# A change to a kernel

A Trainium2 kernel in Tile. Each change is traced through the code before it is run; then its result is given, and at the end why.

## The inputs

From the reference program:

~~~python
D_MODEL = 2048
BATCH = 1
SEQ = 256
DEPTH = 1
GRID_W = 64
HEAD_DIM = 128
NA_HEADS = 4
NA_WIN_R = 8
NA_WIN_C = 16
DA_HEADS = 4
DA_QK_DIM = 64
DA_V_DIM = 2 * DA_QK_DIM
DA_BLOCK = 128
GDN_HEADS = 8
GDN_DK = 128
GDN_DV = 128
GDN_CONV = 5
GDN_CHUNK = 64
N_BRANCHES = 3
FFN_HIDDEN = (((8 * D_MODEL + 2) // 3 + 255) // 256) * 256
RMS_EPS = 1e-6
NA_W = NA_HEADS * HEAD_DIM
DA_QK_W = DA_HEADS * 2 * DA_QK_DIM
DA_V_W = DA_HEADS * DA_V_DIM
GDN_K_W = GDN_HEADS * GDN_DK
GDN_V_W = GDN_HEADS * GDN_DV
GDN_CONV_CH = 2 * GDN_K_W + GDN_V_W
IN_SIZES = (NA_W, NA_W, NA_W, DA_QK_W, DA_QK_W, DA_V_W, GDN_K_W, GDN_K_W, GDN_V_W, GDN_V_W, 2 * GDN_HEADS, 2 * GDN_HEADS)
IN_WIDTH = sum(IN_SIZES)
kernel_name = "hybrid_natten_diffattn_gdn_block"
_drawn_inputs = setup_inputs
def setup_inputs(seed: int = 0) -> dict:
    key = jax.random.key(seed)
    ks = jax.random.split(key, 32)
    f32 = jnp.float32
    L, D = DEPTH, D_MODEL
    def nrm(k, shape, scale):
        return jax.random.normal(k, shape, f32) * scale
    dt = jnp.exp(jax.random.uniform(ks[18], (L, 2, GDN_HEADS), f32, math.log(1e-3), math.log(1e-1)))
    return {
        "x": nrm(ks[0], (BATCH, SEQ, D), 1.0),
        "c": nrm(ks[1], (BATCH, D), 1.0),
        "ada_w": nrm(ks[2], (L, D, 6 * D), 0.5 * D ** -0.5),
        "ada_b": nrm(ks[3], (L, 6 * D), 0.02),
        "norm1_g": 1.0 + nrm(ks[4], (L, D), 0.02),
        "norm2_g": 1.0 + nrm(ks[5], (L, D), 0.02),
        "w_in": nrm(ks[6], (L, D, IN_WIDTH), D ** -0.5),
        "gate_w": nrm(ks[7], (L, D, N_BRANCHES * D), D ** -0.5),
        "gate_b": nrm(ks[8], (L, N_BRANCHES * D), 0.1),
        "na_qnorm_g": 1.0 + nrm(ks[9], (L, HEAD_DIM), 0.02),
        "na_knorm_g": 1.0 + nrm(ks[10], (L, HEAD_DIM), 0.02),
        "na_rpb": nrm(ks[11], (L, NA_HEADS, 2 * NA_WIN_R - 1, 2 * NA_WIN_C - 1), 0.1),
        "da_qnorm_g": 1.0 + nrm(ks[12], (L, DA_QK_DIM), 0.02),
        "da_knorm_g": 1.0 + nrm(ks[13], (L, DA_QK_DIM), 0.02),
        "da_lambda": nrm(ks[14], (L, 4, DA_QK_DIM), 0.1),
        "da_subln_g": 1.0 + nrm(ks[15], (L, DA_V_DIM), 0.02),
        "gdn_conv_w": nrm(ks[16], (L, GDN_CONV, GDN_CONV_CH), GDN_CONV ** -0.5),
        "gdn_a_log": jnp.log(jax.random.uniform(ks[17], (L, 2, GDN_HEADS), f32, 1.0, 16.0)),
        "gdn_dt_bias": dt + jnp.log(-jnp.expm1(-dt)),
        "gdn_norm_g": 1.0 + nrm(ks[19], (L, GDN_DV), 0.02),
        "w_branch_a": nrm(ks[20], (L, NA_W, D), NA_W ** -0.5),
        "w_branch_b": nrm(ks[21], (L, DA_V_W, D), DA_V_W ** -0.5),
        "w_branch_c": nrm(ks[22], (L, GDN_V_W, D), GDN_V_W ** -0.5),
        "w_out": nrm(ks[23], (L, D, D), D ** -0.5),
        "ffn_w1": nrm(ks[24], (L, D, FFN_HIDDEN), D ** -0.5),
        "ffn_w3": nrm(ks[25], (L, D, FFN_HIDDEN), D ** -0.5),
        "ffn_w2": nrm(ks[26], (L, FFN_HIDDEN, D), FFN_HIDDEN ** -0.5),
    }
def setup_inputs(seed=0):
    import zlib
    import numpy as np
    out = dict(_drawn_inputs(seed))
    spreads = {}
    factors = {'norm1_g': 8.0,
     'norm2_g': 8.0,
     'gate_b': 8.0,
     'na_qnorm_g': 8.0,
     'na_knorm_g': 8.0,
     'na_rpb': 8.0,
     'da_qnorm_g': 8.0,
     'da_knorm_g': 8.0,
     'da_lambda': 5.346,
     'da_subln_g': 8.0,
     'gdn_norm_g': 8.0}
    for name, (base, spread) in spreads.items():
        noise = np.random.default_rng([zlib.crc32(name.encode()), seed]).standard_normal(out[name].shape)
        drawn = base * np.exp(spread * noise) if base else spread * noise
        out[name] = jnp.asarray(drawn.astype(out[name].dtype))
    for name, factor in factors.items():
        out[name] = (out[name] * factor).astype(out[name].dtype)
    return out
~~~

## The kernel

This version passes the check below. Parts that the changes do not touch are left out, as marked.

~~~python
import numpy as np
import concourse.bass as bass
from concourse import mybir
F32 = mybir.dt.float32
F32R = mybir.dt.float32r
AF = mybir.ActivationFunctionType
ALU = mybir.AluOpType
AX = mybir.AxisListType
PSUM = bass.MemoryType.PSUM
P = 128
T = 256
D = 2048
# ... lines 13 to 31 stand in the diff
        res.append(list(range(k0, k0 + n)))
        k0 += n
    return res
def stream_plan():
    groups = []
    for s, ks in enumerate(slice_tiles()):
        for n in range(len(WIN_ORDER)):
            groups.append((("in", s, n), [("win", k, n) for k in ks]))
    for n in range(16):
        groups.append((("ga", n), [("gate", k, n) for k in range(16)]))
    for n in range(16):
        groups.append((("pa", n), [("wa", k, n) for k in range(4)]))
    for n in range(16):
        groups.append((("gb", n), [("gate", k, 16 + n) for k in range(16)]))
        groups.append((("pb", n), [("wb", k, n) for k in range(4)]))
    for n in range(16):
        groups.append((("gc", n), [("gate", k, 32 + n) for k in range(16)]))
    for n in range(16):
        groups.append((("pc", n), [("wc", k, n) for k in range(8)]))
    for n in range(16):
        groups.append((("out", n), [("wout", k, n) for k in range(16)]))
    for n in range(44):
        groups.append((("f1", n), [("w1", k, n) for k in range(16)]))
        groups.append((("f3", n), [("w3", k, n) for k in range(16)]))
    for n in range(16):
# ... lines 57 to 83 stand in the diff
        uid[0] += 1
        return "%s_%d" % (s, uid[0])
    def page(name, dt=F32, p=None):
        return (p or pgp).tile([P, 1024], dt, tag="pg", name=nm(name))
    def half(name, dt=F32):
        return hpp.tile([P, 512], dt, tag="hp", name=nm(name))
    def quarter(name):
        return mtp.tile([P, T], F32, tag="mt", name=nm(name))
    def psd():
        return ps.tile([P, 512], F32, tag="sd", name=nm("sd"))
    def pmm():
        return ps.tile([P, 512], F32, tag="mm", name=nm("mm"))
    def small(name, w, p=None):
        return (p or one).tile([P, w], F32, name=nm(name))
    mm, act, V = nc.tensor.matmul, nc.scalar.activation, nc.vector
    tt, stt, ts = V.tensor_tensor, V.scalar_tensor_tensor, V.tensor_scalar
    nosync = mybir.DependencyInfo(mybir.DependencyClass.NoSync, mybir.DependencyReason.DATA)
    phase = {"gate": None, "ins": []}
    def special(i):
        if phase["gate"] is not None:
            tc.add_manual_dep(i.ins, phase["gate"].ins.name, nosync, reason="table phase")
        phase["ins"].append(i)
        return i
    def new_phase(name):
        g = nc.scalar.preload_act_table_set(name)
        for i in phase["ins"]:
            tc.add_manual_dep(g.ins, i.ins.name, nosync, reason="table phase")
        if phase["gate"] is not None:
            tc.add_manual_dep(g.ins, phase["gate"].ins.name, nosync, reason="table phase")
        phase["gate"], phase["ins"] = g, []
    def sact(*a, **k):
        return special(act(*a, **k))
    vt = small("vec", V_N)
    nc.scalar.dma_start(vt, vec)
    om = small("om", 2 * P)
    ONE, MEAN = om[:, :P], om[:, P:]
    V.memset(MEAN, 1.0 / P)
    V.memset(ONE, 1.0)
# ... lines 122 to 128 stand in the diff
        return vt[:, i:i + 1]
    xpg = []
    for j in range(4):
        t = page("x")
        nc.sync.dma_start(t, xT[j])
        xpg.append(t)
    def tile_of(pages, k):
        return pages[k // 4][:, (k % 4) * T:(k % 4 + 1) * T]
# ... lines 137 to 143 stand in the diff
    acc = {}
    def ada_units(gi):
# ... lines 146 to 188 stand in the diff
    new_phase(SET_LNEXP)
    rstd = small("rstd", T)
    def finish_rms(pt, dst):
        v, y = quarter("v"), quarter("y")
        ts(v, pt[:, :T], 1.0 / 16, EPS, op0=ALU.mult, op1=ALU.add)
        sact(dst, pt[:, :T], AF.Ln, bias=eps, scale=1.0 / 16)
        sact(dst, dst, AF.Exp, scale=-0.5)
        tt(y, dst, dst, op=ALU.mult)
        stt(y, y, -0.5, v, op0=ALU.mult, op1=ALU.mult)
        stt(dst, y, 1.5, dst, op0=ALU.add, op1=ALU.mult)
    pt = psd()
    for j in range(4):
        sq = page("sq")
        act(sq, xpg[j], AF.Square)
# ... lines 203 to 209 stand in the diff
    G = small("G", 32)
    def make_h(hh, hl, pages, ks, r, sh, scl, g, goff):
        k0, w = ks[0], len(ks)
        stt(G[:, goff + k0:goff + k0 + w], mod[:, scl + k0:scl + k0 + w], 1.0,
            vt[:, g + k0:g + k0 + w], op0=ALU.add, op1=ALU.mult)
        for k in ks:
            t = quarter("ht")
            s = mod[:, sh + k:sh + k + 1]
            stt(t, tile_of(pages, k), G[:, goff + k:goff + k + 1], r, op0=ALU.mult, op1=ALU.mult)
            hi = tile_of(hh, k)
            act(hi, t, AF.Identity, bias=s)
            stt(tile_of(hl, k), t, s, hi.bitcast(F32), op0=ALU.add, op1=ALU.subtract)
    def split(hi, lo, src):
        nc.scalar.copy(hi, src)
        tt(lo, src, hi.bitcast(F32), op=ALU.subtract)
    hh = [page("hh", F32R) for _ in range(4)]
    hl = [page("hl", F32R) for _ in range(4)]
    make_h(hh, hl, xpg, slice_tiles()[0], rstd, 0, 16, V_G1, 0)
    U = {}
    def upage(key):
        if key not in U:
            U[key] = page("u" + key)
        return U[key]
    def u_of(n):
        name = WIN_ORDER[n]
        if name == "ba":
            if "ba" not in U:
                U["ba"] = small("ba", T, sdp)
            return U["ba"]
# ... lines 239 to 265 stand in the diff
            pt = psd()
            for i in range(4):
                b = j * 4 + i
                nc.tensor.transpose(pt[:, i * P:(i + 1) * P], u[:, b * P:(b + 1) * P], IDN)
            nc.scalar.copy(dst[:, j * 512:(j + 1) * 512], pt)
            yield
    def transpose_p(p):
        pt = psd()
        for kt in range(2):
            for qt in range(2):
                nc.tensor.transpose(pt[:, kt * T + qt * P:kt * T + (qt + 1) * P],
                                    p[:, qt * T + kt * P:qt * T + (kt + 1) * P], IDN)
        r = half("pT")
        nc.scalar.copy(r, pt)
        return r
    def na_side():
        bias = [page("nab") for _ in range(2)]
# ... lines 283 to 304 stand in the diff
                sact(s[:, w], s[:, w], AF.Exp, bias=m[:, qt:qt + 1], accum_out=z[:, qt:qt + 1])
            yield
            V.reciprocal(z, z)
            for qt in range(2):
                w = slice(qt * T, (qt + 1) * T)
                ts(s[:, w], s[:, w], z[:, qt:qt + 1], None, op0=ALU.mult)
            pT = transpose_p(s)
            yield
            po = psd()
            for kt in range(2):
                mm(po[:, :T], vt_[:, (h * 2 + kt) * P:(h * 2 + kt + 1) * P], pT[:, kt * T:(kt + 1) * T],
                   start=(kt == 0), stop=(kt == 1))
            split(yh[:, h * T:(h + 1) * T], yl[:, h * T:(h + 1) * T], po[:, :T])
            yield
    def lam_side():
        lt = small("lt", 132, sdp)
        for j in range(2):
            tt(lt[:, j * 64:(j + 1) * 64], lamt[:, j * 128:j * 128 + 64], lamt[:, j * 128 + 64:j * 128 + 128], op=ALU.mult)
        V.tensor_reduce(lt[:, 128:130], lt[:, 0:128].rearrange("p (a b) -> p a b", a=2), AX.X, ALU.add)
        sact(lt[:, 128:130], lt[:, 128:130], AF.Exp)
        stt(lt[:, 130:131], lt[:, 128:129], LAM_INIT, lt[:, 129:130], op0=ALU.add, op1=ALU.subtract)
        ts(lt[:, 131:132], col(V_SUB), 1.0 - LAM_INIT, None, op0=ALU.mult)
        ydict["lam"] = lt[:, 130:131]
        ydict["sub"] = lt[:, 131:132]
# ... lines 329 to 359 stand in the diff
                    w = slice(j * T, (j + 1) * T)
                    sact(s[:, w], s[:, w], AF.Exp, bias=mx[:, j:j + 1], accum_out=z[:, j:j + 1])
                yield
                V.reciprocal(z, z)
                maps.append(s)
                zs.append(z)
            tt(zs[1], zs[1], ydict["lam"].broadcast_to([P, 2]), op=ALU.mult)
            for j in range(2):
                w = slice(j * T, (j + 1) * T)
                ts(maps[1][:, w], maps[1][:, w], zs[1][:, j:j + 1], None, op0=ALU.mult)
                stt(a[:, (1 - j) * T:(2 - j) * T], maps[0][:, w], zs[0][:, j:j + 1], maps[1][:, w],
                    op0=ALU.mult, op1=ALU.subtract)
            yield
            pT = transpose_p(a)
            yield
            po = psd()
            for kt in range(2):
                mm(po[:, :T], vt_[:, (h * 2 + kt) * P:(h * 2 + kt + 1) * P], pT[:, kt * T:(kt + 1) * T],
# ... lines 378 to 384 stand in the diff
            yield
    def conv_side(page_i):
        u = U["c%d" % page_i]
# ... lines 388 to 400 stand in the diff
            u = U["z%d" % j]
            for s in (slice(0, 512), slice(512, 1024)):
                sact(u[:, s], u[:, s], AF.Silu)
            yield
    gd = {}
    def bcast(colap, n):
        return colap.unsqueeze(2).broadcast_to([P, n, P])
    def three(t, n=4):
        return t.rearrange("p (h n) -> p h n", h=n)
    def gdn_small():
        ba = U["ba"]
        x = half("gx")
        gb = half("gb")
        V.memset(gb[:, :T], 0.0)
        b, al, w = ba[0:16, :T], ba[32:48, :T], x[0:16, :T]
        sact(w, b, AF.Exp, scale=-1.0)
        ts(w, w, 1.0, None, op0=ALU.add)
        V.reciprocal(gb[0:16, :T], w)
        xa, xb = x[32:48, :T], x[32:48, T:]
        ts(al, al, vt[32:48, V_DTB:V_DTB + 1], None, op0=ALU.add)
        act(xa, al, AF.Abs)
        sact(xa, xa, AF.Exp, scale=-1.0)
        sact(xa, xa, AF.Ln, bias=1.0)
        stt(xb, al, 0.0, xa, op0=ALU.max, op1=ALU.add)
        ea = small("ea", 1, sdp)
        sact(ea[32:48, :], vt[32:48, V_ALOG:V_ALOG + 1], AF.Exp)
        ts(gb[32:48, :T], xb, ea[32:48, :], -1.0, op0=ALU.mult, op1=ALU.mult)
        yield
        gt = small("gt", 96, sdp)
        pt = psd()
        for c in range(2):
            nc.tensor.transpose(pt[:, c * P:(c + 1) * P], gb[:, c * P:(c + 1) * P], IDN)
        V.tensor_copy(gt[:].rearrange("p (c n) -> p c n", c=2), pt[:, :T].rearrange("p (c n) -> p c n", c=2)[:, :, 0:48])
        yield
        pt = psd()
        for c in range(2):
            g0 = c * 48 + 32
            mm(pt[:, c * 32:c * 32 + 8], TRIF, gt[:, g0:g0 + 8], start=True, stop=True)
            mm(pt[:, c * 32 + 8:c * 32 + 16], TRIB, gt[:, g0 + 8:g0 + 16], start=True, stop=True)
            mm(pt[:, c * 32 + 16:c * 32 + 32], ONE, gt[:, g0:g0 + 16], start=True, stop=True)
        gc = small("gc", 64, sdp)
        V.tensor_copy(gc, pt[:, :64])
        g3 = gc[:].rearrange("p (c n) -> p c n", c=2)
        beg, ekt = small("beg", 32, sdp), small("ekt", 32, sdp)
        b3, e3 = beg[:].rearrange("p (c n) -> p c n", c=2), ekt[:].rearrange("p (c n) -> p c n", c=2)
        sact(b3, g3[:, :, 0:16], AF.Exp)
        tt(b3, b3, gt[:].rearrange("p (c n) -> p c n", c=2)[:, :, 0:16], op=ALU.mult)
        tt(e3, g3[:, :, 16:32], g3[:, :, 0:16], op=ALU.subtract)
        sact(ekt, ekt, AF.Exp)
# ... lines 450 to 457 stand in the diff
        for i in range(4):
            h = hg * 4 + i
            for pt, tri, o in ((pf, TRIF, 32), (pb, TRIB, 40)):
                g = gt[:, c * 48 + o + h:c * 48 + o + h + 1].broadcast_to([P, P])
                mm(pt[:, i * P:(i + 1) * P], g, tri, start=True, stop=True)
        yield
        cf = bcast(gc[:, c * 32 + hg * 4:c * 32 + hg * 4 + 4], 4)
        cb = bcast(gc[:, c * 32 + 8 + hg * 4:c * 32 + 8 + hg * 4 + 4], 4)
        tb = half("tb")
        if ("d1", hg) not in gd:
            for name in ("d1", "d2", "qg"):
                gd[(name, hg)] = page(name)
        cs = slice(c * 512, (c + 1) * 512)
        d1, d2, qs = gd[("d1", hg)][:, cs], gd[("d2", hg)][:, cs], gd[("qg", hg)][:, cs]
        tt(three(d1), three(pf[:]), cf, op=ALU.subtract)
        tt(three(tb[:]), three(pb[:]), cb, op=ALU.subtract)
        sact(qs, pf if c == 1 else pb, AF.Exp)
        yield
        tt(d2, d1, tb, op=ALU.min)
        tt(d1, d1, tb, op=ALU.max)
        sact(d2, d2, AF.Exp)
        sact(d1, d1, AF.Exp, scale=-1.0)
        q = U["c%d" % hg][:].rearrange("p (h c n) -> p h c n", h=4, c=2)
        tt(three(qs), three(qs), q[:, :, c, :], op=ALU.mult)
        yield
    def gdn_prep(hg, c):
        gt = gd["gt"]
        q, k = U["c%d" % hg], U["c%d" % (2 + hg)]
        cs = slice(c * 512, (c + 1) * 512)
# ... lines 487 to 504 left out
        tt(A, d1, pk, op=ALU.mult)
        tt(A, A, bm, op=ALU.mult)
        gd[("A", hg, c)] = A
        kq = page("kq")
        tt(d2, d2, pq, op=ALU.mult)
# ... lines 510 to 519 left out
    def gdn_inverse(hg, c):
        A = gd.pop(("A", hg, c))
        X, Y = page("X"), page("Y")
# ... lines 523 to 558 left out
    def gdn_tokens(hg, c):
# ... lines 560 to 571 left out
        kk, vb = page("kk"), page("vb")
# ... lines 573 to 581 left out
    def gdn_first(hg, c):
        Y, vb, kk = gd.pop(("Y", hg, c)), gd.pop(("vb", hg, c)), gd.pop(("kk", hg, c))
# ... lines 584 to 592 left out
        pt = psd()
# ... lines 594 to 597 left out
        pt = psd()
# ... lines 599 to 604 left out
    def gdn_second(hg):
# ... lines 606 to 615 left out
        for c in range(2):
            uu, so, kq = gd.pop(("uu", hg, c)), gd[("sw", hg, 1 - c)], gd.pop(("kq", hg, c))
            qg = gd[("qg", hg)]
            k1, k2 = (0, 512) if c == 0 else (512, 0)
            pt = psd()
            for i in range(4):
                d = pt[:, i * P:(i + 1) * P]
                mm(d, uu[:, i * P:(i + 1) * P], kq[:, k1 + i * P:k1 + (i + 1) * P], start=True, stop=False)
                mm(d, uu[:, 512 + i * P:512 + (i + 1) * P], kq[:, k2 + i * P:k2 + (i + 1) * P], start=False, stop=False)
                mm(d, so[:, i * P:(i + 1) * P], qg[:, c * 512 + i * P:c * 512 + (i + 1) * P], start=False, stop=True)
            nc.scalar.copy(o4[:, :, c, :], three(pt[:]))
            yield
        gd[("o", hg)] = o
        for c in range(2):
            gd.pop(("sw", hg, c))
# ... lines 631 to 637 stand in the diff
            tt(o[:, s], o[:, s], z[:, s], op=ALU.mult)
            split(yh[:, s], yl[:, s], o[:, s])
            yield
        ydict["c%d" % hg] = (yh, yl)
    def both(a, b):
        while a or b:
            if a and next(a, "end") == "end":
                a = None
            yield
            if b and next(b, "end") == "end":
                b = None
            yield
# ... lines 650 to 660 stand in the diff
            for c in range(2):
                yield from gdn_tokens(hg, c)
                yield from gdn_first(hg, c)
            yield from gdn_second(hg)
        new_phase(SET_LNEXP)
# ... lines 666 to 671 stand in the diff
            if next(side[0], "end") == "end":
                side.pop(0)
            else:
                n -= 1
    def flush():
        while side:
            run_side(1 << 30)
    plan = stream_plan()
    tiles = []
    for gi, (key, tl) in enumerate(plan):
# ... lines 682 to 702 stand in the diff
    pages = {}
    x2 = []
    def operands(key):
        t = key[0]
        if t in ("in", "ga", "gb", "gc"):
            return hh, hl
        if t == "pa":
            return [ydict["a"][0]], [ydict["a"][1]]
        if t == "pb":
            return [ydict["b"][0]], [ydict["b"][1]]
        if t == "pc":
            return [ydict["c0"][0], ydict["c1"][0]], [ydict["c0"][1], ydict["c1"][1]]
        if t == "out":
            return pages["mh"], pages["ml"]
        if t in ("f1", "f3"):
# ... lines 718 to 729 left out
    def evac(key, pt):
# ... lines 731 to 746 left out
            m = tile_of(pages["ga"], n)
# ... lines 748 to 757 left out
        elif t == "out":
            x1 = tile_of(x2, n)
            stt(x1, p, mod[:, 32 + n:33 + n], x1, op0=ALU.mult, op1=ALU.add)
            sq = quarter("sq2")
            act(sq, x1, AF.Square)
            if n == 0:
                pages["ss"] = psd()
            mm(pages["ss"][:, :T], MEAN, sq, start=(n == 0), stop=(n == 15))
        elif t == "f1":
            s = quarter("sl")
            sact(s, p, AF.Silu)
            pages["sl"] = s
        elif t == "f3":
            s = pages["sl"]
            tt(s, s, p, op=ALU.mult)
            split(rpage("hidh", n), rpage("hidl", n), s)
        elif t == "f2":
            x1 = tile_of(x2, n)
            stt(x1, p, mod[:, 80 + n:81 + n], x1, op0=ALU.mult, op1=ALU.add)
            nc.scalar.dma_start(out[n], x1)
    def before(key):
# ... lines 779 to 786 stand in the diff
            flush()
            new_phase(SET_SIGM)
            for pgt in pages["ga"]:
                sact(pgt, pgt, AF.Sigmoid)
            side.append(gdn_main())
        if t == "pc" and n == 0:
            flush()
            for j in range(4):
                tl = page("x")
                nc.sync.dma_start(tl, xT[j])
                x2.append(tl)
        if t == "out" and n == 0:
            side_es.close()
            late.append(pool("late", 4))
        if t == "f1" and n == 0:
            finish_rms(pages["ss"], rstd)
            pages["h2h"] = [page("h2h", F32R, late[0]) for _ in range(4)]
            pages["h2l"] = [page("h2l", F32R) for _ in range(4)]
            new_phase(SET_SILU)
# ... lines 806 to 843 stand in the diff
            key, tl = plan[gi]
            if ki == 0:
                before(key)
                gstate[gi] = pmm()
            pt = gstate[gi]
            ah, al = operands(key)
            k = tl[ki][1]
            w = slice(j * P, (j + 1) * P)
            mm(pt[:, :T], wh[:, w], tile_of(ah, k), start=(ki == 0), stop=False)
            mm(pt[:, :T], wh[:, w], tile_of(al, k), start=False, stop=False)
            mm(pt[:, :T], wl[:, w], tile_of(ah, k), start=False, stop=last)
            if last:
# ... lines 856 to 863 stand in the diff
    f32 = np.float32
    r = {}
    r["xT"] = np.ascontiguousarray(
        f["x"][0].T.reshape(4, 4, P, T).transpose(0, 2, 1, 3).reshape(4, P, 1024))
    win = f["w_in"][0]
    o = np.cumsum([0, 512, 512, 512, 512, 512, 512, 1024, 1024, 1024, 1024, 16, 16])
    ba = np.zeros((D, P), f32)
    ba[:, 0:16] = win[:, o[10]:o[11]]
    ba[:, 32:48] = win[:, o[11]:o[12]]
    part = {"c": win[:, o[6]:o[9]], "z": win[:, o[9]:o[10]], "n": win[:, :o[3]], "d": win[:, o[3]:o[6]]}
    cols = np.concatenate([ba if n == "ba" else part[n[0]][:, int(n[1:]) * P:(int(n[1:]) + 1) * P]
                           for n in WIN_ORDER], axis=1)
    ws = {"win": cols, "gate": f["gate_w"][0], "wa": f["w_branch_a"][0], "wb": f["w_branch_b"][0],
# ... lines 877 to 889 stand in the diff
    r["ada"] = np.concatenate(parts)
    vec = np.zeros((P, V_N), f32)
    vec[:, V_ADAB:V_ADAB + 96] = f["ada_b"][0].reshape(96, P).T
    vec[:, V_G1:V_G1 + 16] = f["norm1_g"][0].reshape(16, P).T
    vec[:, V_G2:V_G2 + 16] = f["norm2_g"][0].reshape(16, P).T
    vec[:, V_GB:V_GB + 48] = f["gate_b"][0].reshape(48, P).T
    vec[:, V_CW:V_CW + 120] = f["gdn_conv_w"][0].reshape(5, 24, P).transpose(2, 1, 0).reshape(P, 120)
    vec[:, V_C:V_C + 16] = f["c"][0].reshape(16, P).T
    vec[:, V_NAQ] = f["na_qnorm_g"][0]
    vec[:, V_NAK] = f["na_knorm_g"][0]
    vec[:, V_DAQ] = np.tile(f["da_qnorm_g"][0], 2)
    vec[:, V_DAK] = np.tile(f["da_knorm_g"][0], 2)
    vec[:, V_SUB] = f["da_subln_g"][0]
    vec[:, V_GN] = f["gdn_norm_g"][0]
    vec[32:48, V_ALOG] = f["gdn_a_log"][0].reshape(16)
    vec[32:48, V_DTB] = f["gdn_dt_bias"][0].reshape(16)
    r["vec"] = vec
# ... lines 907 to 913 stand in the diff
        cst[:, C_XOR + l * P:C_XOR + (l + 1) * P] = ((i[:, None] >> l) ^ (i[None] >> l)) == 1
    cst[:, C_RAMP:C_RAMP + 384] = np.abs(i[:, None] + 128 - np.arange(384)[None])
    r["cst"] = cst
    tok = np.arange(T)
    row, cl = tok // 64, tok % 64
    st = np.clip(cl - 8, 0, 48)
    dr = row[None] - row[:, None] + 7
    dc = cl[None] - cl[:, None]
    ok = (cl[None] >= st[:, None]) & (cl[None] < st[:, None] + 16)
    b = f["na_rpb"][0][:, dr, np.clip(dc + 15, 0, 30)]
    b = np.where(ok[None], b, f32(-1e30)).astype(f32)
    r["nab"] = np.ascontiguousarray(b.reshape(2, 2, 2, P, T).transpose(0, 3, 1, 2, 4).reshape(2, P, 1024))
    r["lamv"] = np.ascontiguousarray(np.broadcast_to(f["da_lambda"][0].reshape(1, 256), (P, 256)))
    return r
_NAMES = ["xT", "wst", "ada", "vec", "cst", "nab", "lamv"]
def kernel(**inputs):
# ... lines 930 to 934 left out
    args = [nc.dram_tensor(n, arrays[n].shape, F32, kind="ExternalInput").ap() for n in _NAMES]
    args.append(nc.dram_tensor("out", (16, P, T), F32, kind="ExternalOutput").ap())
# ... lines 937 to 941 left out
~~~

## The check

Each version is built for the chip and then run in the instruction-level simulator with its race detector on. The run must end, and the outputs must be finite and agree with the reference within bounds. A version can fail by a data race, a semaphore race, a deadlock, NaN or inf, wrong values, a read of memory that it has not written, or a refusal by the build. The simulator fills memory that was never written with NaN and refuses most reads of bytes that still belong to an earlier tile. Tile gives a tile its slot at its first write; tiles of one tag take their slots in the order in which the code first writes them, while other ready work may be reordered; a deadlock over slots is found when the kernel is built. The race detector takes semaphore waits and drains, with what follows from them, as order. Queue order serves between TensorE's matmuls and transposes, except in the row-tile case below; on another engine it does not order a compute instruction's write after an earlier compute instruction's read, whatever the distance. It also counts as data races, when nothing orders them, two engines on one PSUM bank and 32-partition quadrant, reads included; two matmuls from different row tiles of one tiling mode into one bank and quadrant; and two Pool instructions in which different Q7 cores both read or both write the same 16 partitions, the cores being counted from each operand's start partition. A wait on an engine's compute instruction covers its earlier compute instructions. Most reads of SBUF or PSUM bytes last written under another tensor's name are refused, padding included.

## Change 1, to the kernel above

~~~diff
--- before.py
+++ after.py
@@ -13,19 +13,20 @@
 KT = 16
 EPS = 1e-6
 LAM_INIT = 0.2
-SLICES = [2, 3, 4, 7]
-NPAGE, NHALF = 33, 4
+SLICES = [3, 5, 8]
+NPAGE, NHALF = 32, 4
 SET_LNEXP = "natural_log_exp_and_others"
 SET_SILU = "silu_and_others"
 SET_SIGM = "sigmoid_and_others"
-WIN_ORDER = ["ba"] + ["z%d" % i for i in range(8)]
+WIN_ORDER = ["n%d" % i for i in range(12)]
 for _i in range(12):
-    WIN_ORDER += ["c%d" % (2 * _i), "n%d" % _i, "c%d" % (2 * _i + 1), "d%d" % _i]
+    WIN_ORDER += ["c%d" % (2 * _i), "d%d" % _i, "c%d" % (2 * _i + 1)]
+WIN_ORDER += ["z%d" % i for i in range(8)] + ["ba"]
 V_ADAB, V_G1, V_G2, V_GB, V_CW, V_C = 0, 96, 112, 128, 176, 296
 V_NAQ, V_NAK, V_DAQ, V_DAK, V_SUB, V_GN, V_ALOG, V_DTB = range(312, 320)
 V_N = 320
-C_ID, C_BLK, C_TRIF, C_TRIB, C_XOR, C_RAMP = 0, 128, 256, 384, 512, 512 + 7 * 128
-C_N = C_RAMP + 384
+C_ID, C_TRIF, C_TRIB, C_XOR, C_RAMP, C_BLK = 0, 128, 256, 384, 384 + 7 * 128, 768 + 7 * 128
+C_N = C_BLK + 2
 def slice_tiles():
     k0, res = 0, []
     for n in SLICES:
@@ -57,27 +58,31 @@
         groups.append((("f2", n), [("w2", k, n) for k in range(44)]))
     return groups
 def ada_plan():
-    res = []
+    res, need = [], []
     for ks in slice_tiles():
-        cols = [k for k in ks] + [16 + k for k in ks]
-        res.append((cols, max(1, 16 // len(cols))))
+        a, b = [k for k in ks], [16 + k for k in ks]
+        gs = [a + b] if 2 * len(ks) <= 8 else [a, b]
+        need.append(list(range(len(res), len(res) + len(gs))))
+        res += [(g, 8 // len(g)) for g in gs]
     for sec in (2, 3, 4, 5):
-        for j in range(4):
-            res.append(([16 * sec + 4 * j + i for i in range(4)], 4))
-    return res
+        need.append(list(range(len(res), len(res) + 4)))
+        res += [([16 * sec + 4 * j + i for i in range(4)], 2) for j in range(4)]
+    return res, need
 def hybrid_kernel(tc, xT, wst, ada, vec, cst, nab, lamv, out):
     nc = tc.nc
     from contextlib import ExitStack
     es = ExitStack()
     pool = lambda name, bufs, **k: es.enter_context(tc.tile_pool(name=name, bufs=bufs, **k))
     one = pool("one", 1)
-    rawp = pool("raw", 3)
+    rawp = pool("raw", 6)
     whl = pool("whl", 3)
     mtp = pool("mt", 3)
+    accp = pool("acc", 1)
     pgp = pool("pg", NPAGE)
     ps = pool("ps", 4, space=PSUM)
     side_es = ExitStack()
     sdp = side_es.enter_context(tc.tile_pool(name="sdp", bufs=1))
+    sdp2 = side_es.enter_context(tc.tile_pool(name="cv", bufs=2))
     hpp = side_es.enter_context(tc.tile_pool(name="hp", bufs=NHALF))
     uid = [0]
     def nm(s):
@@ -122,7 +127,8 @@
     ct = small("cst", C_N, sdp)
     lamt = small("lam", 256, sdp)
     IDN = ct[:, C_ID:C_ID + P]
-    BLK, TRIF, TRIB = ct[:, C_BLK:C_BLK + P], ct[:, C_TRIF:C_TRIF + P], ct[:, C_TRIB:C_TRIB + P]
+    MEAN1 = MEAN[:, 0:1]
+    BLK, TRIF, TRIB = ct[:, C_BLK:C_BLK + 2], ct[:, C_TRIF:C_TRIF + P], ct[:, C_TRIB:C_TRIB + P]
     eps = small("eps", 1)
     V.memset(eps, EPS)
     def col(i):
@@ -137,7 +143,7 @@
     sc = small("sc", 16)
     sact(sc, vt[:, V_C:V_C + 16], AF.Silu)
     mod = small("mod", 96)
-    aplan = ada_plan()
+    aplan, aneed = ada_plan()
     aoff = [0]
     for cols, r in aplan:
         aoff.append(aoff[-1] + len(cols) * P * D)
@@ -146,43 +152,40 @@
         cols, r = aplan[gi]
         n = len(cols)
         nt = -(-16 // r)
-        hf = -(-n // 2) if n * P > 1024 else n
+        w = n * P
         def unit(u):
             k0 = u * r
             rr = min(r, 16 - k0)
-            raw = rawp.tile([P, 2048], F32, tag="raw", name=nm("araw"))
-            o = aoff[gi] + k0 * P * n * P
-            src = ada[o:o + P * rr * n * P].rearrange("(p f) -> p f", p=P)
-            nc.sync.dma_start(raw[:, :rr * n * P], src)
+            raw = rawp.tile([P, 1024], F32, tag="raw", name=nm("araw"))
+            o = aoff[gi] + k0 * P * w
+            nc.sync.dma_start(raw[:, :rr * w], ada[o:o + P * rr * w].rearrange("(p f) -> p f", p=P))
             if u == 0:
-                acc[gi] = [page("acc") for _ in range(-(-n // hf))]
-                if gi == 0:
-                    acc[gi] = [acc[gi][0][:, :512], acc[gi][0][:, 512:]]
+                if w <= 512:
+                    acc[gi] = [accp.tile([P, 512], F32, tag="acc", name=nm("acc"))]
+                else:
+                    acc[gi] = [page("acc") for _ in range(2 if gi == 0 else 1)]
             for kk in range(rr):
                 k = k0 + kk
-                for j, c0 in enumerate(range(0, n, hf)):
-                    a = acc[gi][k % 2 if gi == 0 else j]
-                    w = (min(n, c0 + hf) - c0) * P
-                    src = raw[:, (kk * n + c0) * P:(kk * n + c0) * P + w]
-                    if k == 0 or (gi == 0 and k == 1):
-                        ts(a[:, :w], src, sc[:, k:k + 1], None, op0=ALU.mult)
-                    else:
-                        stt(a[:, :w], src, sc[:, k:k + 1], a[:, :w], op0=ALU.mult, op1=ALU.add)
+                src = raw[:, kk * w:(kk + 1) * w]
+                a = acc[gi][k % len(acc[gi])][:, :w]
+                if k < len(acc[gi]):
+                    ts(a, src, sc[:, k:k + 1], None, op0=ALU.mult)
+                else:
+                    stt(a, src, sc[:, k:k + 1], a, op0=ALU.mult, op1=ALU.add)
             if u == nt - 1:
                 pt = psd()
                 for i in range(n):
-                    l = acc[gi] if gi == 0 else [acc[gi][i // hf]]
-                    for j, a in enumerate(l):
-                        mm(pt[:, i:i + 1], a[:, (i % hf) * P:(i % hf + 1) * P], ONE[:, 0:1],
-                           start=(j == 0), stop=(j == len(l) - 1))
+                    for j, a in enumerate(acc[gi]):
+                        mm(pt[:, i:i + 1], a[:, i * P:(i + 1) * P], ONE[:, 0:1],
+                           start=(j == 0), stop=(j == len(acc[gi]) - 1))
                 i = 0
                 while i < n:
                     j = i
                     while j + 1 < n and cols[j + 1] == cols[j] + 1:
                         j += 1
                     c = cols[i]
-                    w = j - i + 1
-                    tt(mod[:, c:c + w], pt[:, i:j + 1], vt[:, V_ADAB + c:V_ADAB + c + w], op=ALU.add)
+                    d = c + j - i + 1
+                    tt(mod[:, c:d], pt[:, i:j + 1], vt[:, V_ADAB + c:V_ADAB + d], op=ALU.add)
                     i = j + 1
                 del acc[gi]
         return [lambda u=u: unit(u) for u in range(nt)]
@@ -203,7 +206,9 @@
         for i in range(4):
             mm(pt[:, :T], MEAN, sq[:, i * T:(i + 1) * T], start=(j + i == 0), stop=(j == 3 and i == 3))
     finish_rms(pt, rstd)
-    for u in ada_units(0):
+    def units_of(i):
+        return [u for g in aneed[i] for u in ada_units(g)]
+    for u in units_of(0):
         u()
     nc.scalar.dma_start(ct, cst)
     nc.scalar.dma_start(lamt, lamv)
@@ -239,27 +244,38 @@
         i = int(name[1:])
         return upage(name[0] + str(i // 4))[:, (i % 4) * T:(i % 4 + 1) * T]
     ydict = {}
-    def rms_page(u, lhs, g, newton=False):
+    def rms_cols(u, ones, st):
+        n = ones.shape[-1]
         sq = page("sq")
         act(sq, u, AF.Square)
-        r = page("r")
-        yield
+        yield
+        pt = psd()
+        for i in range(8):
+            mm(pt[:, i * n:(i + 1) * n], sq[:, i * P:(i + 1) * P], ones, start=True, stop=True)
+        v, r, y = st[:, :8 * n], st[:, 16:16 + 8 * n], st[:, 32:32 + 8 * n]
+        ts(v, pt[:, :8 * n], EPS, None, op0=ALU.add)
+        sact(r, v, AF.Ln)
+        sact(r, r, AF.Exp, scale=-0.5)
+        tt(y, r, r, op=ALU.mult)
+        stt(y, y, -0.5, v, op0=ALU.mult, op1=ALU.mult)
+        stt(r, y, 1.5, r, op0=ALU.add, op1=ALU.mult)
+        yield
+    def rms_page(u, ones, g, name):
+        n = ones.shape[-1]
+        st = small(name, 48, sdp)
+        yield from rms_cols(u, ones, st)
+        r = st[:, 16:16 + 8 * n]
+        if n > 1:
+            w = page("rw")
+            V.tensor_copy(w[:].rearrange("p (a b) -> p a b", b=P // n), r.unsqueeze(2).broadcast_to([P, 8 * n, P // n]))
         for j in range(2):
             pt = psd()
-            mm(pt, lhs, sq[:, j * 512:(j + 1) * 512], start=True, stop=True)
+            for i in range(4):
+                b = j * 4 + i
+                l = r[:, b:b + 1].broadcast_to([P, P]) if n == 1 else w[:, b * P:(b + 1) * P]
+                mm(pt[:, i * P:(i + 1) * P], l, IDN, start=True, stop=True)
             s = slice(j * 512, (j + 1) * 512)
-            if newton:
-                ts(sq[:, s], pt, EPS, None, op0=ALU.add)
-            sact(r[:, s], pt, AF.Ln, bias=eps)
-        yield
-        for j in range(2):
-            s = slice(j * 512, (j + 1) * 512)
-            sact(r[:, s], r[:, s], AF.Exp, scale=-0.5)
-            if newton:
-                tt(sq[:, s], sq[:, s], r[:, s], op=ALU.mult)
-                stt(sq[:, s], sq[:, s], -0.5, r[:, s], op0=ALU.mult, op1=ALU.mult)
-                stt(r[:, s], sq[:, s], 1.5, r[:, s], op0=ALU.add, op1=ALU.mult)
-            stt(u[:, s], u[:, s], g, r[:, s], op0=ALU.mult, op1=ALU.mult)
+            stt(u[:, s], u[:, s], g, pt, op0=ALU.mult, op1=ALU.mult)
             yield
     def to_tokens(u, dst, n=4):
         for j in range(2):
@@ -283,22 +299,30 @@
         for j in range(2):
             nc.sync.dma_start(bias[j], nab[j])
         q, k, v = U["n0"], U["n1"], U["n2"]
-        yield from rms_page(q, MEAN, col(V_NAQ), True)
-        yield from rms_page(k, MEAN, col(V_NAK), True)
+        st = small("nast", 112, sdp)
+        gqk = st[:, 96:97]
+        tt(gqk, col(V_NAQ), col(V_NAK), op=ALU.mult)
+        yield from rms_page(k, MEAN1, gqk, "nak")
+        yield from rms_cols(q, MEAN1, st)
+        rq = st[:, 16:24]
+        ts(rq, rq, float(P) ** -0.5, None, op0=ALU.mult)
         vt_ = page("vtok")
         yield from to_tokens(v, vt_)
         yh, yl = page("yah", F32R), page("yal", F32R)
         ydict["a"] = (yh, yl)
-        st = small("nast", 32, sdp)
         for h in range(4):
             pt = psd()
             for qt in range(2):
                 mm(pt[:, qt * T:(qt + 1) * T], q[:, h * T + qt * P:h * T + (qt + 1) * P],
                    k[:, h * T:(h + 1) * T], start=True, stop=True)
             s = half("s")
-            stt(s, pt, float(P) ** -0.5, bias[h // 2][:, (h % 2) * 512:(h % 2 + 1) * 512], op0=ALU.mult, op1=ALU.add)
-            yield
-            m, z = st[:, h * 8:h * 8 + 2], st[:, h * 8 + 2:h * 8 + 4]
+            for qt in range(2):
+                w = slice(qt * T, (qt + 1) * T)
+                b0 = (h % 2) * 512 + qt * T
+                stt(s[:, w], pt[:, w], rq[:, h * 2 + qt:h * 2 + qt + 1], bias[h // 2][:, b0:b0 + T],
+                    op0=ALU.mult, op1=ALU.add)
+            yield
+            m, z = st[:, 48 + h * 8:50 + h * 8], st[:, 50 + h * 8:52 + h * 8]
             V.tensor_reduce(m, s[:].rearrange("p (a b) -> p a b", a=2), AX.X, ALU.max, negate=True)
             for qt in range(2):
                 w = slice(qt * T, (qt + 1) * T)
@@ -329,31 +353,36 @@
     def da_side():
         q, k, v = U["d0"], U["d1"], U["d2"]
         lam_side()
-        g8 = small("g8", 1, sdp)
-        ts(g8, col(V_DAQ), 0.125, None, op0=ALU.mult)
-        yield from rms_page(q, BLK, g8, True)
-        yield from rms_page(k, BLK, col(V_DAK), True)
+        st = small("dast", 128, sdp)
+        gqk = st[:, 112:113]
+        tt(gqk, col(V_DAQ), col(V_DAK), op=ALU.mult)
+        yield from rms_page(k, BLK, gqk, "dak")
+        yield from rms_cols(q, BLK, st)
+        rq = st[:, 16:32]
+        ts(rq, rq, 0.125, None, op0=ALU.mult)
         vt_ = page("vtok")
         yield from to_tokens(v, vt_)
         yh, yl = page("ybh", F32R), page("ybl", F32R)
         ydict["b"] = (yh, yl)
-        st = small("dast", 64, sdp)
         o = page("o")
-        c0 = ct[:]
-        ramp = bass.AP(c0.tensor, c0.offset + C_RAMP, [list(c0.ap[0]), [P, 2], [1, T]])
         for h in range(4):
             a = half("a")
             maps, zs = [], []
+            al = half("al")
+            act(al[:, :384], ct[:, C_RAMP:C_RAMP + 384], AF.Copy, scale=-(2.0 ** (-2 * (h + 1))))
             for m in range(2):
                 pt = psd()
                 for qt in range(2):
                     mm(pt[:, (1 - qt) * T:(2 - qt) * T], q[m * 64:(m + 1) * 64, h * T + qt * P:h * T + (qt + 1) * P],
                        k[m * 64:(m + 1) * 64, h * T:(h + 1) * T], start=True, stop=True)
                 s = half("s")
-                s3, p3 = s[:].rearrange("p (a b) -> p a b", a=2), pt[:].rearrange("p (a b) -> p a b", a=2)
-                stt(s3, ramp, -(2.0 ** (-2 * (h + 1))), p3, op0=ALU.mult, op1=ALU.add)
+                for qt in range(2):
+                    w, b0 = slice((1 - qt) * T, (2 - qt) * T), (h * 2 + qt) * 2 + m
+                    stt(s[:, w], pt[:, w], rq[:, b0:b0 + 1], al[:, (1 - qt) * P:(1 - qt) * P + T],
+                        op0=ALU.mult, op1=ALU.add)
                 yield
-                b0 = h * 16 + m * 8
+                s3 = s[:].rearrange("p (a b) -> p a b", a=2)
+                b0 = 48 + h * 16 + m * 8
                 mx, z = st[:, b0:b0 + 2], st[:, b0 + 2:b0 + 4]
                 V.tensor_reduce(mx, s3, AX.X, ALU.max, negate=True)
                 for j in range(2):
@@ -378,7 +407,7 @@
                    start=(kt == 0), stop=(kt == 1))
             nc.scalar.copy(o[:, h * T:(h + 1) * T], po[:, :T])
             yield
-        yield from rms_page(o, MEAN, ydict["sub"])
+        yield from rms_page(o, MEAN1, ydict["sub"], "sub")
         for j in range(2):
             s = slice(j * 512, (j + 1) * 512)
             split(yh[:, s], yl[:, s], o[:, s])
@@ -388,13 +417,13 @@
         for i in range(4):
             t = page_i * 4 + i
             src = u[:, i * T:(i + 1) * T]
-            a = half("cv")
-            ts(a[:, :T], src, col(V_CW + t * 5 + 2), None, op0=ALU.mult)
+            a = sdp2.tile([P, T], F32, tag="cv", name=nm("cv"))
+            act(a, src, AF.Copy, scale=col(V_CW + t * 5 + 2))
             for tap in (0, 1, 3, 4):
                 d = tap - 2
                 lo, hi = max(0, -d), T - max(0, d)
                 stt(a[:, lo:hi], src[:, lo + d:hi + d], col(V_CW + t * 5 + tap), a[:, lo:hi], op0=ALU.mult, op1=ALU.add)
-            sact(src, a[:, :T], AF.Silu)
+            sact(src, a, AF.Silu)
             yield
     def z_side():
         for j in range(2):
@@ -450,8 +479,8 @@
         gd.update(gt=gt, gc=gc, beg=beg, ekt=ekt)
         yield
     def gdn_norms(hg):
-        yield from rms_page(U["c%d" % hg], ONE, float(P) ** -0.5)
-        yield from rms_page(U["c%d" % (2 + hg)], ONE, 1.0)
+        yield from rms_page(U["c%d" % hg], ONE[:, 0:1], float(P) ** -0.5, "gq")
+        yield from rms_page(U["c%d" % (2 + hg)], ONE[:, 0:1], 1.0, "gk")
     def gdn_decay(hg, c):
         gt, gc = gd["gt"], gd["gc"]
         pf, pb = psd(), psd()
@@ -631,7 +660,7 @@
         gd.pop(("qg", hg))
     def gdn_final(hg):
         o = gd.pop(("o", hg))
-        yield from rms_page(o, MEAN, col(V_GN))
+        yield from rms_page(o, MEAN1, col(V_GN), "gn")
         yh, yl = page("ych", F32R), page("ycl", F32R)
         z = U["z%d" % hg]
         for s in (slice(0, 512), slice(512, 1024)):
@@ -650,11 +679,15 @@
     def gdn_early():
         for hg in range(2):
             yield from gdn_norms(hg)
-        for hg in range(2):
-            for c in range(2):
-                yield from gdn_decay(hg, c)
+        for c in range(2):
+            yield from gdn_decay(0, c)
     def gdn_main():
         for hg in range(2):
+            if hg == 1:
+                new_phase(SET_LNEXP)
+                for c in range(2):
+                    yield from gdn_decay(1, c)
+                new_phase(SET_SIGM)
             for c in range(2):
                 yield from gdn_prep(hg, c)
             yield from both(gdn_inverse(hg, 0), gdn_inverse(hg, 1))
@@ -666,6 +699,9 @@
         for hg in range(2):
             yield from gdn_final(hg)
         new_phase(SET_SIGM)
+    def to_phase(name):
+        new_phase(name)
+        yield
     side = []
     def run_side(n):
         while n > 0 and side:
@@ -682,21 +718,21 @@
         for i in range(len(tl)):
             tiles.append((gi, i, i == len(tl) - 1))
     nhalf = len(tiles) // 8
-    raws, convs = {}, {}
-    def load(ch):
-        if ch in raws or ch >= nhalf // 2:
+    raws, convs, loaded = {}, {}, set()
+    def load(hx):
+        if hx in loaded or hx >= nhalf:
             return
-        t = rawp.tile([P, 2048], F32, tag="raw", name=nm("raw"))
-        nc.sync.dma_start(t, wst[ch])
-        raws[ch] = t
+        loaded.add(hx)
+        t = rawp.tile([P, 1024], F32, tag="raw", name=nm("raw"))
+        nc.sync.dma_start(t, wst[hx])
+        raws[hx] = t
     def conv(hx):
         if hx in convs or hx >= nhalf:
             return
-        load(hx // 2)
-        src = raws[hx // 2][:, (hx % 2) * 1024:(hx % 2 + 1) * 1024]
+        load(hx)
         a = whl.tile([P, 1024], F32R, tag="wh", name=nm("wh"))
         b = whl.tile([P, 1024], F32R, tag="wl", name=nm("wl"))
-        split(a, b, src)
+        split(a, b, raws.pop(hx))
         convs[hx] = (a, b)
     gstate = {}
     late = []
@@ -779,8 +815,6 @@
         t, n = key[0], key[-1]
         if t == "in" and n == 0 and key[1] > 0:
             make_h(hh, hl, xpg, slice_tiles()[key[1]], rstd, 0, 16, V_G1, 0)
-        if t == "in" and key[1] == 3 and n == 0:
-            new_phase(SET_SILU)
         if t == "ga" and n == 0:
             xpg.clear()
         if t == "pa" and n == 0:
@@ -806,38 +840,39 @@
             make_h(pages["h2h"], pages["h2l"], x2, list(range(16)), rstd, 48, 64, V_G2, 16)
     def after(key):
         t, n = key[0], key[-1]
-        if t == "in" and key[1] == 3:
+        if t == "in" and key[1] == len(SLICES) - 1:
             name = WIN_ORDER[n]
+            if name == "n11":
+                side.append(na_side())
+            elif name == "c3":
+                side.append(to_phase(SET_SILU))
+            elif name == "ba":
+                side.append(z_side())
+                side.append(to_phase(SET_LNEXP))
+                side.extend([gdn_small(), da_side(), gdn_early()])
             if name[0] == "c" and int(name[1:]) % 4 == 3:
                 side.append(conv_side(int(name[1:]) // 4))
-            elif name == "z7":
-                side.append(z_side())
-            elif name == "d11":
-                flush()
-                new_phase(SET_LNEXP)
-                side.extend([na_side(), gdn_small(), da_side(), gdn_early()])
     first = {}
     for i, (gi, _, _) in enumerate(tiles):
-        first.setdefault(plan[gi][0], i // 16)
+        first.setdefault(plan[gi][0], i // 8)
     hooks = {}
     def spread(units, c0, c1):
         for i, u in enumerate(units):
             hooks.setdefault(c0 + i * (c1 - c0) // len(units), []).append(u)
-    for s in range(1, 4):
+    ns = len(SLICES)
+    for s in range(1, ns):
         c0, c1 = first[("in", s - 1, 0)], first[("in", s, 0)]
-        spread(ada_units(s), c0, c0 + max(1, (c1 - c0) * 9 // 10))
-    rest = [u for g in range(4, 16) for u in ada_units(g)]
-    spread(rest, first[("pa", 0)], first[("out", 12)])
-    rest = [u for g in range(16, 20) for u in ada_units(g)]
-    spread(rest, first[("f1", 2)], first[("f2", 0)])
+        spread(units_of(s), c0, c0 + max(1, (c1 - c0) * 9 // 10))
+    spread([u for i in range(3) for u in units_of(ns + i)], first[("ga", 4)], first[("out", 12)])
+    spread(units_of(ns + 3), first[("f1", 2)], first[("f2", 0)])
     LA = 2
     for hx in range(nhalf):
-        if hx % 2 == 0:
-            for u in hooks.get(hx // 2, []):
-                u()
-            load(hx // 2 + 1)
+        for u in hooks.get(hx, []):
+            u()
         for i in range(hx, hx + LA + 1):
             conv(i)
+        load(hx + LA + 1)
+        load(hx + LA + 2)
         wh, wl = convs.pop(hx)
         for j in range(8):
             gi, ki, last = tiles[hx * 8 + j]
@@ -856,8 +891,6 @@
                 evac(key, gstate.pop(gi))
                 after(key)
             run_side(1) if j % 2 == 0 else None
-        if hx % 2 == 1:
-            raws.pop(hx // 2)
     es.close()
 def pack(inputs):
     f = {k: np.asarray(v) for k, v in inputs.items()}
@@ -877,13 +910,13 @@
           "wc": f["w_branch_c"][0], "wout": f["w_out"][0], "w1": f["ffn_w1"][0], "w3": f["ffn_w3"][0],
           "w2": f["ffn_w2"][0]}
     tl = [t for _, g in stream_plan() for t in g]
-    wst = np.empty((len(tl) // 16, P, 16, P), f32)
+    wst = np.empty((len(tl) // 8, P, 8, P), f32)
     for i, (w, k, n) in enumerate(tl):
-        wst[i // 16, :, i % 16, :] = ws[w][k * P:(k + 1) * P, n * P:(n + 1) * P]
-    r["wst"] = wst.reshape(len(tl) // 16, P, 2048)
+        wst[i // 8, :, i % 8, :] = ws[w][k * P:(k + 1) * P, n * P:(n + 1) * P]
+    r["wst"] = wst.reshape(len(tl) // 8, P, 1024)
     aw = f["ada_w"][0].reshape(16, P, 96, P)
     parts = []
-    for cs, rr in ada_plan():
+    for cs, rr in ada_plan()[0]:
         sub = aw[:, :, cs, :]
         for k0 in range(0, 16, rr):
             parts.append(sub[k0:k0 + rr].transpose(1, 0, 2, 3).ravel())
@@ -907,7 +940,7 @@
     i = np.arange(P)
     cst = np.zeros((P, C_N), f32)
     cst[:, C_ID:C_ID + P] = np.eye(P)
-    cst[:, C_BLK:C_BLK + P] = (i[:, None] // 64 == i[None] // 64) / 64.0
+    cst[:, C_BLK:C_BLK + 2] = (i[:, None] // 64 == np.arange(2)[None]) / 64.0
     cst[:, C_TRIF:C_TRIF + P] = i[:, None] <= i[None]
     cst[:, C_TRIB:C_TRIB + P] = i[:, None] >= i[None]
     for l in range(7):
~~~

### Trace

1. Hunks in order.
 - Constants: `SLICES` [3,5,8], `NPAGE` 32, a new `WIN_ORDER`, and new `cst` columns (BLK is 2 wide, at the end).
 - `ada_plan` returns groups and `need`.
 - Pools: raw 6×4 KiB, new `acc` (1×2 KiB) and `cv` (2×1 KiB).
 - `ada_units` gets a new unit size. `rms_cols`/`rms_page` compute statistics with tokens on partitions.
 - `na_side` and `da_side` fold rq into the scores; `al` is a new half tile. Conv uses `cv`.
 - gdn decay of hg 1 moves into `gdn_main`. `to_phase` is new.
 - Weight loading goes per 1024 columns. `after`, the hooks and the packing follow.

2. Window order. 12 n + 36 (c, d, c) + 8 z + 1 ba = 57 groups, as before (1+8+48). Names c0..c23 and d0..d11 are all present. Packing builds `cols` from the same list and `wst` from `stream_plan`, now 8 tiles per row. 57·16=912, plus 768, 64, 64, 128, 256, 1408 and 704, gives 4304 tiles, or 538 rows exactly.

3. Ada units.
 - Slice 0: 6 columns, `r`=1, w=768, 16 units, two pages. k=0 and 1 take `ts`, k=2 adds to page 0. Both are written before use.
 - Slice 1: two groups of 5 (w=640), one page each.
 - Slice 2: two groups of 8 (w=1024), one page each.
 - Sections: 4 columns, `r`=2, w=512, so `rr*w`=1024 fits raw. `w <= 512` sends them to `accp`.
 - With one acc slot, the next group's first `ts` comes after the previous group's matmuls in code order, so the wait is backward only.
 - Offsets `aoff[gi] + k0*P*w` match `sub[k0:k0+rr].transpose(1,0,2,3)`.

4. Are the mod columns ready in time? Slice 1 units sit in hooks below 171//8=21, and `make_h` for slice 1 runs inside row 21. Sections 2–4 run from ga 4 to out 12. Section 2 is the first third, ahead of `out` 0, and sections 3 and 4 end before f1 0. Section 5 ends before f2 0. All but section 2 are closed by `spread`'s upper bound.

5. Weight pipeline. At hx, `conv` covers hx..hx+2 and `load` covers hx+3 and hx+4. `raws.pop` happens once per half because `convs` blocks a second conversion. The `loaded` set blocks a second load after the pop. Two preloaded raws plus short-lived ada raws fit 6 slots. `whl` keeps three live pairs in three slots.

6. `rms_cols`. `mm(pt[:, i*n:(i+1)*n], sq block, ones)` gives [token, n]. Each is a complete start/stop write; the next start clears bits, not data, as the Trainium skill's PSUM page states, so earlier columns stay intact. v, r, y occupy 0:16, 16:32 and 32:48, and the tile is 48 wide. The Newton step is r·(1.5 − 0.5·v·r²), which is correct.
 `rms_page`: lhsT `r[:, b]` broadcast against IDN gives out[m, x] = r[x]. For n=2, `w` column b·128+j·64+x holds r[b·2+j], so output partitions 0–63 get j=0 and 64–127 get j=1, matching BLK.
 The final `stt` has one PSUM tensor input and one SBUF tensor, which VectorE permits. The broadcast stationary form already stands in `gdn_decay`.

7. NA. k carries gq·gk·rk, and rq sits at column h·2+qt, the block of q columns h·T+qt·P. rq includes 128^-0.5. Bias offset (h%2)·512+qt·T is the old slice. m and z reach column 76, and gqk is 96, so there is no overlap in 112 columns.

8. DA. The rq column (h·2+qt)·2+m equals block·2+half. `al` offset (1−qt)·P: the old ramp AP stepped P for slot 1, and slot 1 is qt=0, the same. m/z reach column 108; gqk is 112.
 Halves: is a fifth live at once? `a` is first written after both scores, when `al` has had its last read. First writes run al, s0, s1, a, then pT. When `a` is written at most s0 and s1 need to stay, and pT finds al's slot. Four slots suffice.

9. Conv. `act(a, src, AF.Copy, scale=col(...))` fills all 256 columns before the tap `stt`s. The Silu overwrites src after its reads, which Tile orders. A per-partition scale is an ordinary ACTIVATE operand. Two `cv` slots, each finished per channel tile.

10. Side order. na is queued at n11 in the last slice, with the n pages complete. At c3 the SILU phase is queued before `conv_side(0)`, since the name test precedes the append. At ba: z_side, LNEXP, gdn_small, da, early. Every producer of c, d, z and ba precedes its reader. `pa` flushes.
 Sigmoids of gb may fall inside the LNEXP phase of decay 1. The old `gdn_final` phase had yields too, and the Trainium skill's ScalarE page says the back end places a load before an activation that needs one, so this costs time only. The phase dependencies point backward in code order, so no cycle.

11. Page slots, 32.
 - Input slices: x 4, hh/hl 8, U 14, acc 1 = 27.
 - na, after x's last read: 22 + bias 2, vtok, ya 2 = 27.
 - da during ga: hh/hl 8, z 2, c 6, d 3, ya 2, ga 4, vtok, yb 2, o = 29, plus sq = 30.
 - Main, hg 0: 8+2+6, yb 2, ga 4, decay 3 = 25. After prep, d1, d2 and c0 are free (22). A, kq, X, Y for two chunks add 8 = 30. The old early decay of hg 1 would add 3, giving 33, exactly the old limit.
 - hg 1, with yb: about 30.
 Some gdn and gate lines are left out, but the printed ones fit.

12. SBUF in bytes. Raw 24576, whl 24576, mt 3072, acc 2048, pages 131072, hp 8192, cv 2048: 195584, equal to the old sum (33 pages, no acc or cv).
 `one`: 1280+1024+32+64+384+1024+128 = 3936.
 sdp: cst 6688, lam 1024, ba 1024, lt 544, nast 448, dast 512, nine 48-wide tiles 1728, and ea/gt/gc/beg/ekt 928: 12896.
 Total 212416 against about 212,800 (about 208 KiB), about 400 to spare. Close, but it fits on the printed tiles. The late pool's 16384 fits in the 23136 released.

13. PSUM. Tags sd and mm at 4 each fill 8 banks. Decay holds two, and `ss` one during out while ada units use another. No new holder crosses a yield.

14. Weighing. No fault follows from the printed code. The riskiest new access is `rms_page`'s broadcast matmul with rq indexing, closed by `b0 = (h * 2 + qt) * 2 + m` matching `i * n`. The residual risk is space and pages in unprinted lines. The forecast is that the version passes.

Verdict before the run: it passes the check (chance of passing: 81 in 100).

### Result

The version passed the check.

## Why change 1 passed

A near version deadlocked:

~~~text
DeadlockException: Deadlock detected!
Tile Y_996_6328 (needed by I-6330, InstTensorCopy from kernel.py::550) is waiting for a slot of tag 'pg' of pool 'pg' (bufs=32); all of that tag's slots are held by X_993_6317, X_995_6327, Y_994_6318, acc_972_6219, d1_889_5611, d1_902_5698, d2_903_5699, ga_752_4764, ga_828_5215, ga_905_5707, ga_944_6007, hh_40_205, hh_41_206, hh_42_207, hh_43_208, hl_44_209, hl_45_210, hl_46_211, hl_47_212, kq_981_6260, kq_987_6295, qg_891_5613, qg_904_5700, uc1_123_549, uc2_141_645, uc3_159_737, uc4_175_825, uc5_198_929, uz0_213_1018, uz1_221_1069, ybh_768_4863, ybl_769_4864.
[cut]
~~~

From that version to this one:

~~~diff
--- before.py
+++ after.py
@@ -78,9 +78,10 @@
     whl = pool("whl", 3)
     mtp = pool("mt", 3)
+    accp = pool("acc", 1)
     pgp = pool("pg", NPAGE)
     ps = pool("ps", 4, space=PSUM)
     side_es = ExitStack()
     sdp = side_es.enter_context(tc.tile_pool(name="sdp", bufs=1))
-    sdp2 = side_es.enter_context(tc.tile_pool(name="cv", bufs=3))
+    sdp2 = side_es.enter_context(tc.tile_pool(name="cv", bufs=2))
     hpp = side_es.enter_context(tc.tile_pool(name="hp", bufs=NHALF))
     uid = [0]
@@ -160,5 +161,8 @@
             nc.sync.dma_start(raw[:, :rr * w], ada[o:o + P * rr * w].rearrange("(p f) -> p f", p=P))
             if u == 0:
-                acc[gi] = [page("acc") for _ in range(2 if gi == 0 else 1)]
+                if w <= 512:
+                    acc[gi] = [accp.tile([P, 512], F32, tag="acc", name=nm("acc"))]
+                else:
+                    acc[gi] = [page("acc") for _ in range(2 if gi == 0 else 1)]
             for kk in range(rr):
                 k = k0 + kk
@@ -676,9 +680,13 @@
         for hg in range(2):
             yield from gdn_norms(hg)
-        for hg in range(2):
-            for c in range(2):
-                yield from gdn_decay(hg, c)
+        for c in range(2):
+            yield from gdn_decay(0, c)
     def gdn_main():
         for hg in range(2):
+            if hg == 1:
+                new_phase(SET_LNEXP)
+                for c in range(2):
+                    yield from gdn_decay(1, c)
+                new_phase(SET_SIGM)
             for c in range(2):
                 yield from gdn_prep(hg, c)
~~~

The near version broke in `gdn_inverse` for hg 0, where `page("X"), page("Y")` are taken for both chunks out of 32 `pg` slots. The near version's message shows 32 holders and a `Y` still waiting, so 33 were needed. Four of the holders are `acc_972`, `d1_902`, `d2_903` and `qg_904`.

The differing lines account for all four. `if w <= 512:` sends the four-column ada accumulators to `accp`. `gdn_early` now runs only `gdn_decay(0, c)`, and `gdn_decay(1, c)` waits for `if hg == 1:` in `gdn_main`. At this point that leaves 33 − 4 = 29 pages. Either edit alone would leave 32 or 30 here; whether that is enough later is not run.

The SBUF side holds too. `accp` costs 2048 bytes and `cv` at two buffers gives back 1024. By the trace's sum about 400 bytes remain, and with three `cv` buffers the total would be about 600 over, which likely explains that edit.

The deciding rule, a tag's slots bounded by `bufs` with the shortage found at build, comes from the message and the check's statement.

On a chip. No chip run of this version is shown, and a pass in the simulator leaves that open.

The trace in hindsight. The deciding step is 11, with the `accp` routing from step 3.

Step 11 is wrong in "After prep, d1, d2 and c0 are free (22). A, kq, X, Y for two chunks add 8 = 30". The message still holds `d1_889` and lists no page named A, so A likely lives in d1, on left-out lines. The count is 23 + 6 = 29. Its 33 for early decay matches the message only by chance: it needs 29 + 3 plus one `acc` page that the step does not count. The hg 1 figure, "about 30", is a guess over left-out lines.

Step 14 ranks the broadcast matmul riskiest, although the near version broke on pages.

The byte sum in step 12 recounts to 212416. The pass settles the doubts over space and pages.

To carry over. When a change cuts a shared page tag's slots or moves where its tiles are produced, list every live page at the deepest point, including accumulators interleaved from other work, and recheck the byte total after moving any of them to its own pool.
